# A change to a kernel

A Trainium2 kernel in raw Bass. Each change is traced through the code before it is run; then its result is given, and at the end why.

## The inputs

From the reference program:

~~~python
D_MODEL = 1024
BATCH = 1
SEQ = 256
DEPTH = 4
N_MIXERS = 3
HEAD_DIM = 64
N_HEADS = 12
MIX_WIDTH = N_HEADS * HEAD_DIM
N_MEM = 256
N_MEM_HEADS = 4
MEM_WIDTH = N_MEM_HEADS * HEAD_DIM
ROPE_DIM = HEAD_DIM // 4
ROPE_THETA = 500000.0
POS_OFFSET_RANGE = 8192
IDX_HEADS = 8
IDX_DIM = 64
TOPK_MAX = 256
QBLOCK_A = 64
DIL_PAIRS = ((128, 1), (512, 4), (2048, 16))
B_GROUP_HEADS = 4
B_V_DIM = MIX_WIDTH // B_GROUP_HEADS
MOBA_BLOCK = 256
MOBA_TOPK = 3
QBLOCK_C = 16
D_FF = -(-8 * D_MODEL // (3 * 256)) * 256
ALPHA = (2 * DEPTH) ** 0.25
BETA = (8 * DEPTH) ** -0.25
LN_EPS = 1e-5
WIDTH_A = 3 * MIX_WIDTH + IDX_HEADS * IDX_DIM + IDX_HEADS + IDX_DIM + MEM_WIDTH
WIDTH_BC = 3 * MIX_WIDTH + MEM_WIDTH
DEPTH_2 = 2
RW_HEADS = 8
RW_HEAD = 64
RW_DIM = RW_HEADS * RW_HEAD
RW_LORA_W = 64
RW_LORA_A = 64
RW_LORA_G = 128
RW_SPLITS = [RW_DIM, 2 * RW_DIM, 3 * RW_DIM, 3 * RW_DIM + RW_LORA_W,
             3 * RW_DIM + RW_LORA_W + RW_LORA_A]
SG_GROUPS = 4
SG_CHUNK = 128
def setup_inputs(seed=0):
    out = dict(first_inputs(seed))
    for name, value in second_inputs(seed + 1).items():
        if name != "x":
            out[name + "_2"] = value
    return out
def setup_inputs(seed=0):
    import zlib
    import numpy as np
    out = dict(_drawn_inputs(seed))
    spreads = {}
    factors = {'mem_ln_g': 8.0,
     'mem_ln_b': 5.239,
     'idx_kn_g': 6.04,
     'idx_kn_b': 8.0,
     'rw_w2_2': 8.0,
     'rw_a0_2': 2.786,
     'rw_k_k_2': 6.945,
     'rw_k_a_2': 4.851,
     'rw_gn_g_2': 8.0,
     'rw_gn_b_2': 8.0,
     'sg_ln_g_2': 8.0,
     'sg_ln_b_2': 8.0,
     'mla_q_norm_2': 8.0,
     'mla_kv_norm_2': 8.0,
     'moe_b_group_2': 8.0,
     'moe_b_expert_2': 8.0}
    for name, (base, spread) in spreads.items():
        noise = np.random.default_rng([zlib.crc32(name.encode()), seed]).standard_normal(out[name].shape)
        drawn = base * np.exp(spread * noise) if base else spread * noise
        out[name] = jnp.asarray(drawn.astype(out[name].dtype))
    for name, factor in factors.items():
        out[name] = (out[name] * factor).astype(out[name].dtype)
    return out
~~~

## The kernel

This version passes the check below. Parts that the changes do not touch are left out, as marked.

~~~python
import math
from contextlib import ExitStack, contextmanager
import numpy as np
import concourse.bass as bass
from concourse import mybir
ALU = mybir.AluOpType
ACT = mybir.ActivationFunctionType
AX = mybir.AxisListType
F32 = mybir.dt.float32
I32 = mybir.dt.int32
U32 = mybir.dt.uint32
P = 128
D = 1024
SEQ = 256
NT = SEQ // P
# ... lines 16 to 109 left out
class Tally:
# ... lines 111 to 114 left out
    def skip(self, k=1):
        self.n += k
    def next(self, k=1):
        self.n += k
        return self.value()
# ... lines 120 to 141 left out
def build(nc, A, out):
    ctx = ExitStack()
    with ctx:
# ... lines 145 to 157 left out
        arena = ctx.enter_context(nc.sbuf_tensor("arena", [P, ARENA], F32))
# ... lines 159 to 210 left out
        PAIR = GATE + 768
# ... lines 212 to 215 left out
        spreadT = at(PAIR + 2560, NT, P)
        pair_y = at(PAIR + 2816, D)
# ... lines 218 to 273 left out
        lin = psum("lin", 4)
# ... lines 275 to 280 left out
        tr_full, tr_done = sem("tr_full"), sem("tr_done")
# ... lines 282 to 295 left out
        pair_out, combined, y_added = sem("pair_out"), sem("combined"), sem("y_added")
# ... lines 297 to 488 left out
        def _(pe):
# ... lines 490 to 492 left out
            t_tr = Tally(tr_done, ahead=2)
# ... lines 494 to 501 left out
            t_y = Tally(y_added)
            t_taken = Tally(y_taken)
            t_selected, t_out = Tally(selected), Tally(pair_out)
# ... lines 505 to 515 left out
            def hold(loads):
                full[place[0] % RING].skip(16 * loads)
                place[0] += 1
            def mm(o, lhsT, rhs, start=True, stop=True):
                return nc.tensor.matmul(o, lhsT, rhs, start=start, stop=stop)
# ... lines 521 to 607 left out
            def transposes(pieces, free_slots=0):
                b = tr_items[0] % 2
                tr_items[0] += 1
                if t_tr.due():
                    pe.wait_ge(tr_done, t_tr.value())
# ... lines 613 to 629 left out
            def await_transposes():
                pe.wait_ge(tr_done, tr_items[0])
# ... lines 632 to 951 left out
                pe.wait_ge(ya_done, 1)
                transposes([p_ab[:, 0, b * P:(b + 1) * P] for b in range(4)])
                for t in range(NT):
                    transposes([p_ab[:, t, 2304 + b * P:2304 + (b + 1) * P] for b in range(4)])
                await_transposes()
                def last_rows():
                    pe.wait_ge(ya_done, 2)
                    transposes([p_ab[:, 1, b * P:(b + 1) * P] for b in range(4)], 2)
                    await_transposes()
                pe.wait_ge(y_read, NT)
                output_linear(mixT, 0, last_rows)
            def mla():
                linear_by_tile(xT, D, MLA_IN, lambda: x_columns(1, 1))
                hold(3)
                pe.wait_ge(vec_for_pe, t_vec.next())
                for b0 in range(0, 4, 2):
                    transposes([mla_p[:, t, (b0 + b) * P:(b0 + b + 1) * P] for b in range(2) for t in range(NT)], 1 if b0 == 0 else 0)
                await_transposes()
                linear(latentT[:, 0:2, :], 256, MLA_HEADS * 96)
                linear(latentT[:, 2:4, :], 256, MLA_HEADS * P)
                pe.wait_ge(vec_for_pe, t_vec.next())
                q_src = lambda t, b: mla_qn[:, t, 2 * b:2 * b + 2, :].rearrange("p h d -> p (h d)")
                k_src = lambda t, b: mla_kn[t][:, 2 * b:2 * b + 2, :].rearrange("p h d -> p (h d)")
                for src in (q_src, k_src):
                    for b0 in range(0, 8, 2):
                        transposes([src(t, b0 + b) for b in range(2) for t in range(NT)])
                transposes([mla_kpe[:, t, :, :].rearrange("p a b -> p (a b)") for t in range(NT)])
                for b0 in range(0, 8, 2):
                    transposes([mla_qpe[:, t, 2 * (b0 + b):2 * (b0 + b) + 2, :, :].rearrange("p h a b -> p (h a b)")
                                for b in range(2) for t in range(NT)])
                await_transposes()
                pairs = []
                for b in range(MLA_HEADS // 2):
                    both = [slice(64 * e, 64 * e + 64) for e in range(2)]
                    qpe = mlaT[:, 17 + b, :] if b < 4 else mlaT_more[:, b - 4, :]
                    pairs.append(([[(mlaT[r, b, :], mlaT[r, 8 + b, :]), (qpe[r, :], mlaT[r, 16, :])] for r in both],
                                  [[mla_kv[:, k, 2 * b + e, 64:128] for k in range(NT)] for e in range(2)], True))
                first = attend_pairs(pairs)
                output_linear(mixT, stored={b: first + 1 + b for b in range(KD)})
            def memory_attention(free_slots):
                even_lin()
                linear_columns(memT, 2, lambda: x_columns(1, free_slots))
                linear(memT, D, D)
                await_transposes()
                linear_columns(xT, 2)
                pe.wait_ge(proj_done, t_proj.n + 2)
                attend([([[(xa_qT[:, 2 * h + b, :], xa_kT[:, 2 * h + b, :]) for b in range(2)]],
                         [(2 * h + b, 0, P, [xa_v[:, k, 256 * h + P * b:256 * h + P * b + P] for k in range(NT)]) for b in range(2)])
                        for h in range(XA_HEADS)])
                pe.wait_ge(pv_done, t_pv.n + 2)
                output_linear(mixT)
            def moe(layer):
                await_transposes()
                s = slot(5)
                w = ring[:, s, 0:KD * 36].rearrange("p (k n) -> p k n", k=KD)
                for t in range(NT):
                    if t == 1:
                        x_columns(1, 1)
                        await_transposes()
                    o = sco[:, 0, t * 64:t * 64 + 36]
                    for k in range(KD):
                        mm(o, xT[:, k, t * P:(t + 1) * P], w[:, k, :], start=k == 0, stop=False)
                    last = mm(o, ring[:, s, router_const("one")], ring[:, s, 512:548], start=False)
                last.then_inc(pe_for_vec, 1)
                pe.wait_ge(vec_for_pe, t_vec.next())
                earlier, every = ring[:, s, router_const("earlier")], ring[:, s, router_const("all")]
                mm(sco[:, 1, 0:COLUMNS], earlier, chosen[:, 0, :])
                mm(sco[:, 1, 64:64 + COLUMNS], every, chosen[:, 0, :], stop=False)
                mm(sco[:, 1, 64:64 + COLUMNS], earlier, chosen[:, 1, :], start=False)
                mm(sco[:, 1, 128:128 + COLUMNS], every, chosen[:, 0, :], stop=False)
                mm(sco[:, 1, 128:128 + COLUMNS], every, chosen[:, 1, :], start=False).then_inc(slots_used, 1)
                banks = [tr_items[0] % 2, 1 - tr_items[0] % 2]
                t_columns = Tally(tr_done)
                t_columns.skip(tr_items[0])
                expert_rows = [slice(0, PLACES), slice(PLACES, 2 * PLACES)]
                def gather():
                    pe.wait_ge(selected, t_selected.next())
                    for half in range(2):
                        for k in range(4):
                            for t in range(NT):
# ... lines 1032 to 1043 stand in the diff
                for s in range(RING):
                    per[full[s]] = 16
                t_y.skip(NT)
                with rounds(pe, PAIRS, per):
                    pe.wait_ge(tr_done, t_columns.next(2))
                    for gate_or_up in range(2):
                        for half in range(2):
                            both = [ring[:, slot(), :].rearrange("p (k n) -> p k n", k=4) for _ in range(2)]
                            for k in range(4):
                                for r, wk in zip(expert_rows, both):
                                    last = mm(sco[r, gate_or_up, :], rowsT[:, 4 * half + k, r], wk[:, k, :],
# ... lines 1055 to 1061 stand in the diff
                        for f in range(2):
# ... lines 1063 to 1073 stand in the diff
                            for n in range(2):
                                for r, wd in zip(expert_rows, both):
                                    last = mm(lin[r, n, :], pair_hT[:, 2 * half + f, r], wd[:, f, n * 512:(n + 1) * 512],
                                              start=half + f == 0, stop=half + f == 2)
                                    if f + n == 2:
                                        last.then_inc(slots_used, 1)
# ... lines 1080 to 1088 stand in the diff
                pe.wait_ge(overflow_known, layer + 1)
                overflow = pe.value_load(ints[0:1, 16 + layer:17 + layer], min_val=0, max_val=1)
                t_loaded, t_hidden, t_added = Tally(rest_loaded[layer]), Tally(rest_hidden[layer]), Tally(rest_added[layer])
                with pe.If(overflow):
                    pe.wait_ge(y_added, t_y.value())
                    with rounds(pe, EXPERTS, {t_loaded: 96, t_hidden: 4, t_added: 1}):
                        pe.wait_ge(rest_loaded[layer], t_loaded.next(96))
                        for f in range(4):
                            for slots, lo in (((0, 1), 0), ((2, 3), SEQ)):
                                for k in range(KD):
                                    wk = ring[:, slots[k // 4], :].rearrange("p (k n) -> p k n", k=4)
                                    last = mm(sco[:, 0, lo:lo + SEQ], wk[:, k % 4, f * P:(f + 1) * P], xT[:, k, :],
                                              start=k == 0, stop=k == KD - 1)
                            last.then_inc(rest_gate_up[layer], 1)
                            pe.wait_ge(rest_hidden[layer], t_hidden.next())
                        pe.wait_ge(rest_added[layer], t_added.next())
                        for f in range(4):
                            wd = ring[:, 4 + f // 2, :].rearrange("p (k n) -> p k n", k=2)
                            for t in range(NT):
                                for n in range(2):
                                    last = mm(lin[:, 2 * t + n, :], rest_hT[:, f, t * P:(t + 1) * P], wd[:, f % 2, n * 512:(n + 1) * 512],
                                              start=f == 0, stop=f == 3)
                        last.then_inc(rest_output[layer], 1)
            pe.wait_ge(x_loaded, 16 * 2)
            for t in range(NT):
                for b in range(0, KD, 4):
                    transposes([x[:, t, (b + j) * P:(b + j + 1) * P] for j in range(4)])
            for layer in range(FIRST_LAYERS):
                kind = kind_of(layer)
                proj = projA if kind == 0 else projBC
                width = WIDTH_A if kind == 0 else WIDTH_BC
                await_transposes()
                if layer == 0:
                    linear(xT, D, width)
                    hold(2)
                    memory_columns()
                    await_transposes()
                    linear(memT, D, 512)
                else:
                    linear_by_tile(xT, D, width, lambda: x_columns(1, 1))
                pe.wait_ge(proj_done, t_proj.n + 2)
                qm = width - MEM_HEADS * DH
                for t in range(1):
                    transposes([proj[:, t2, qm + b * P:qm + (b + 1) * P] for b in range(2) for t2 in range(NT)])
                    transposes([mkv[:, t2, b * P:(b + 1) * P] for b in range(2) for t2 in range(NT)])
                if kind < 2:
                    hold(2 if kind == 0 else 1)
                pe.wait_ge(rope_done, t_rope.next())
                for b0 in range(0, 12, 2):
                    transposes([proj[:, t, (b0 + b) * P:(b0 + b + 1) * P] for b in range(2) for t in range(NT)],
                               1 if b0 == 0 and kind == 0 else 0)
                if kind == 0:
                    for b0 in range(0, 4, 2):
                        transposes([proj[:, t, 2304 + (b0 + b) * P:2304 + (b0 + b + 1) * P] for b in range(2) for t in range(NT)])
                    transposes([ki2[:, t, :, :].rearrange("p a d -> p (a d)") for t in range(NT)])
                await_transposes()
                if kind == 0:
                    for t in range(NT):
                        for h in range(0, IDX_HEADS, 4):
                            for step in range(2):
                                for o in range(2):
                                    if step == 0:
                                        if t_dots.due():
                                            pe.wait_ge(dots_done, t_dots.value())
                                    r = slice(64 * o, 64 * o + 64)
                                    last = mm(sco[:, o, step * SEQ:(step + 1) * SEQ], qkT[r, 12 + h // 2 + step, t * P:(t + 1) * P], qkT[r, 16, :])
                                    if step == 1:
                                        last.then_inc(dots_full, 1)
                    pe.wait_ge(dots_done, t_dots.n + 2)
                pairs, mem_pairs = first_block_pairs(kind, proj)
                t_taken.skip(NT)
                if kind == 1:
                    attend_pairs(mem_pairs)
                    pe.wait_ge(pair_stored, pairs_done[0])
                    attend(first_block_units(kind, proj))
                    pe.wait_ge(pv_done, t_pv.n + 2)
                    output_linear(mixT, 1)
                else:
                    first = attend_pairs(mem_pairs + pairs)
                    output_linear(mixT, 0, order=(0, 1, 2, 3, 6, 7, 4, 5),
# ... lines 1169 to 1176 left out
                t_taken.skip(NT)
                hold(2)
            for layer in range(SECOND_LAYERS):
# ... lines 1180 to 1184 left out
                t_taken.skip(NT)
# ... lines 1186 to 1193 left out
                t_taken.skip(NT)
# ... lines 1195 to 1200 left out
        def _(act):
# ... lines 1202 to 1221 left out
            def evacuate_transposes(dst, rows=P, scale=1.0):
# ... lines 1223 to 1227 left out
                nc.scalar.activation(dst, trp[0:rows, b, 0:n].rearrange("p (a b) -> p a b", a=shape[1]),
                                     ACT.Copy, scale=scale).then_inc(tr_done, 1)
# ... lines 1230 to 1288 left out
            def ffn():
                for u in range(FFN_UNITS):
# ... lines 1291 to 1298 left out
                    if u < FFN_UNITS - FFN_HELD:
                        used.skip(1)
                used.skip(FFN_HELD)
            def mixer_ab():
# ... lines 1303 to 1353 left out
                used.skip(4 + 4 + 1 + 6 + 2)
# ... lines 1355 to 1374 left out
            def mla():
                even_lin()
                evacuate_linear(D, MLA_IN, mla_p)
                used.skip(1)
# ... lines 1379 to 1404 left out
            def moe(layer):
                used.skip(1)
# ... lines 1407 to 1416 left out
                def gathered():
                    for half in range(2):
                        act.wait_ge(tr_full, t_tr.next())
                        nc.scalar.activation(rowsT[:, 4 * half:4 * half + 4, :].rearrange("p a b -> p (a b)"), trp[:, banks[half], :],
                                             ACT.Copy).then_inc(tr_done, 1)
                gathered()
                with rounds(act, PAIRS, {t_tr: 4, used: RING}):
                    act.wait_ge(slots_used, used.next(4))
                    nc.scalar.activation(pair_silu, sco[:, 0, :], ACT.Silu).then_inc(silu_done, 1)
                    used.skip(4)
                    act.wait_ge(tr_full, t_tr.next())
                    nc.scalar.activation(pair_hT.rearrange("p a b -> p (a b)"), trp[:, banks[0], :], ACT.Copy).then_inc(tr_done, 1)
                    act.wait_ge(tr_full, t_tr.next())
                    nc.scalar.activation(spreadT.rearrange("p a b -> p (a b)"), trp[:, banks[1], 0:NT * P], ACT.Copy).then_inc(tr_done, 1)
                    gathered()
                    act.wait_ge(slots_used, used.next(4))
                    nc.scalar.activation(pair_y, lin[:, 0:2, :].rearrange("p a b -> p (a b)"), ACT.Copy).then_inc(pair_out, 1)
# ... lines 1434 to 1443 left out
            for layer in range(FIRST_LAYERS):
# ... lines 1445 to 1448 left out
                if layer == 0:
                    used.skip(1)
# ... lines 1451 to 1458 left out
                if kind == 0:
                    used.skip(1)
# ... lines 1461 to 1468 left out
                if kind == 1:
                    attend_pairs(mem_pairs)
                    attend(4, 3, lambda h: 3 * (h + 1) // 2, 0)
                    used.skip(1)
                else:
                    attend_pairs(mem_pairs + [True] * (HEADS // 2))
                used.skip(4 + 1)
# ... lines 1476 to 1480 left out
                used.skip(1)
                columns(xT)
            for layer in range(SECOND_LAYERS):
# ... lines 1484 to 1487 left out
                used.skip(4 + 1)
                tile_columns(xT, 0)
                if layer == 0:
                    used.skip(1)
# ... lines 1492 to 1494 left out
                used.skip(4 + 1)
                columns(xT)
                moe(layer)
                used.skip(1)
# ... lines 1499 to 1511 left out
        def _(dve):
# ... lines 1513 to 1523 left out
            t_y = Tally(y_added)
            t_taken = Tally(y_taken)
            t_combined, t_selection = Tally(combined), Tally(selection_used)
# ... lines 1527 to 1532 left out
            def passed(n, loads=1):
# ... lines 1534 to 1536 left out
                used.skip(n)
# ... lines 1538 to 1706 left out
            def mixer_ab():
# ... lines 1708 to 1753 left out
                t_proj.skip(8)
# ... lines 1755 to 1825 left out
                for t in range(NT):
                    eye = ident[:, :].unsqueeze(1).to_broadcast([P, RW_HEADS, P])
                    for h in range(RW_HEADS):
                        dve.wait_ge(gm_full, t_gm.next())
                        V.tensor_tensor(rw_G[:, h, :], sco[:, h % 2, :], ring[:, const, 0:4 * P], ALU.mult).then_inc(gm_done, 1)
                        t_gm_done.skip(1)
# ... lines 1832 to 1916 left out
            def route():
# ... lines 1918 to 1921 left out
                V.memset(spreadT, 0.0)
                V.memset(pair_y, 0.0).then_inc(pair_out, 1)
# ... lines 1924 to 1937 left out
                    V.tensor_scalar(router[:, t, 8:9], top8[:, t, 0:1], -1.0, None, ALU.mult)
                    ins = V.max_index(ints[:, 8 * t:8 * t + 8], top8[:, t, :], group8[:, t, :])
                ins.then_inc(dve_step, 1)
                dve.wait_ge(dve_step, t_step.next())
                for t in tiles:
                    ins = V.tensor_copy(router[:, t, 0:1], ints[:, 8 * t:8 * t + 1])
                ins.then_inc(dve_step, 1)
                dve.wait_ge(dve_step, t_step.next())
                for t in tiles:
                    ins = V.tensor_scalar(group_hot[:, t, :], numbers[:, 0:GROUPS], router[:, t, 0:1], 1.0, ALU.is_equal, ALU.subtract)
                ins.then_inc(dve_step, 1)
                dve.wait_ge(dve_step, t_step.next())
                ins = V.tensor_scalar(group_hot, group_hot, -MASKED, None, ALU.mult)
                ins.then_inc(dve_step, 1)
                dve.wait_ge(dve_step, t_step.next())
                for t in tiles:
                    ins = V.tensor_tensor(picked[:, t, :, :], logits36[:, t, GROUPS:36].rearrange("p (g e) -> p g e", g=GROUPS),
                                          spread(group_hot[:, t, :], PER_GROUP), ALU.add)
                ins.then_inc(dve_step, 1)
                dve.wait_ge(dve_step, t_step.next())
                experts = [picked[:, t, :, :].rearrange("p g e -> p (g e)") for t in tiles]
                for t in tiles:
                    ins = V.max(top8[:, t, :], experts[t])
                ins.then_inc(dve_step, 1)
                dve.wait_ge(dve_step, t_step.next())
                for t in tiles:
                    ins = V.max_index(ints[:, 8 * t:8 * t + 8], top8[:, t, :], experts[t])
                ins.then_inc(dve_step, 1)
                dve.wait_ge(dve_step, t_step.next())
                for t in tiles:
                    ins = V.tensor_copy(router[:, t, 0:2], ints[:, 8 * t:8 * t + 2])
                ins.then_inc(dve_step, 1)
                for t in tiles:
                    ins = V.tensor_tensor(router[:, t, 10:11], top8[:, t, 1:2], top8[:, t, 0:1], ALU.subtract)
                ins.then_inc(vec_for_act, 1)
                dve.wait_ge(dve_step, t_step.next())
                for t in tiles:
                    ins = V.tensor_scalar(chosen[:, t, 0:EXPERTS], numbers, router[:, t, 0:1], None, ALU.is_equal)
                ins.then_inc(dve_step, 1)
                dve.wait_ge(dve_step, t_step.next())
                for t in tiles:
                    ins = V.scalar_tensor_tensor(chosen[:, t, 0:EXPERTS], numbers, router[:, t, 1:2], chosen[:, t, 0:EXPERTS], ALU.is_equal, ALU.add)
                ins.then_inc(vec_for_pe, 1)
                dve.wait_ge(act_for_vec, t_act.next())
                e2, total, norm, first, second = [router[:, :, c:c + 1] for c in (11, 9, 12, 13, 14)]
                for t in tiles:
                    ins = V.scalar_tensor_tensor(norm[:, t, :], e2[:, t, :], 1.0, total[:, t, :], ALU.add, ALU.mult)
                ins.then_inc(dve_step, 1)
                dve.wait_ge(dve_step, t_step.next())
                for t in tiles:
                    ins = V.reciprocal(first[:, t, :], norm[:, t, :])
                ins.then_inc(dve_step, 1)
                dve.wait_ge(dve_step, t_step.next())
                for t in tiles:
                    ins = V.tensor_tensor(second[:, t, :], first[:, t, :], e2[:, t, :], ALU.mult)
                ins.then_inc(dve_step, 1)
                dve.wait_ge(dve_step, t_step.next())
                for t in tiles:
                    V.tensor_scalar(hot[:, t, :], numbers, router[:, t, 0:1], first[:, t, :], ALU.is_equal, ALU.mult)
                    ins = V.tensor_scalar(gates[:, t, 0:EXPERTS], numbers, router[:, t, 1:2], second[:, t, :], ALU.is_equal, ALU.mult)
                ins.then_inc(dve_step, 1)
                dve.wait_ge(dve_step, t_step.next())
                for t in tiles:
                    V.tensor_tensor(gates[:, t, 0:EXPERTS], gates[:, t, 0:EXPERTS], hot[:, t, :], ALU.add)
                dve.wait_ge(slots_used, used.n)
                V.tensor_reduce(most[:, 0:1], sco[:, 1, 128:128 + EXPERTS], AX.X, ALU.max)
                for t in range(NT):
                    ins = V.tensor_copy(place_of[:, t, :], sco[:, 1, 64 * t:64 * t + COLUMNS])
                ins.then_inc(dve_step, 1)
                dve.wait_ge(dve_step, t_step.next())
            def check_overflow(layer):
                V.tensor_scalar(ints[0:1, 16 + layer:17 + layer], most[0:1, 0:1], float(PLACES), None, ALU.is_gt).then_inc(overflow_known, 1)
            def moe(layer):
                route()
                def select(first):
                    for dst, weight in ((gathering, chosen), (gated, gates)):
                        for t in range(NT):
                            for j in range(2):
                                column = bass.ds(first + j, 1)
                                ins = V.tensor_scalar(dst[:, t, PLACES * j:PLACES * j + PLACES], places, place_of[:, t, column],
# ... lines 2018 to 2024 stand in the diff
                                        ALU.add).then_inc(y_added, 1)
                select(0)
                check_overflow(layer)
                for t in range(NT):
                    V.tensor_scalar(moe_sum[:, t, :], x[:, t, :], ALPHA_2, None, ALU.mult).then_inc(y_added, 1)
                with rounds(dve, PAIRS, {t_silu: 1, used: RING, t_combined: 2, t_y: 2, t_selection: 1}) as i:
                    dve.wait_ge(silu_done, t_silu.next())
                    dve.wait_ge(slots_used, used.next(8))
                    V.tensor_tensor(pair_h, pair_silu, sco[:, 1, :], ALU.mult).then_inc(h_done, 1)
                    used.skip(4)
                    add_combined()
                    dve.wait_ge(selection_used, t_selection.next())
                    select(i * 2 + 2)
                used.skip(-EXPERTS * 6)
                passed(EXPERTS * 6)
                add_combined()
                dve.wait_ge(y_added, t_y.next(2))
                overflow = dve.value_load(ints[0:1, 16 + layer:17 + layer], min_val=0, max_val=1)
                t_rest_silu, t_output, t_added = Tally(rest_silu[layer]), Tally(rest_output[layer]), Tally(rest_added[layer])
                with dve.If(overflow):
                    for t in range(NT):
                        ins = V.scalar_tensor_tensor(late_gates[:, t, :], place_of[:, t, 0:EXPERTS], float(PLACES), gates[:, t, 0:EXPERTS], ALU.is_ge, ALU.mult)
                    ins.then_inc(rest_added[layer], 1)
                    with rounds(dve, EXPERTS, {t_rest_silu: 4, t_output: 1, t_added: 1}) as i:
                        for f in range(4):
                            dve.wait_ge(rest_silu[layer], t_rest_silu.next())
                            V.tensor_tensor(rest_hT[:, f, :], silu_g[:, 0, :], sco[:, 0, SEQ:2 * SEQ], ALU.mult).then_inc(rest_hidden[layer], 1)
                        dve.wait_ge(rest_output[layer], t_output.next())
                        dve.wait_ge(rest_added[layer], t_added.next())
                        for t in range(NT):
                            ins = V.scalar_tensor_tensor(moe_sum[:, t, :], lin[:, 2 * t:2 * t + 2, :].rearrange("p a b -> p (a b)"),
                                                         late_gates[:, t, bass.ds(i, 1)], moe_sum[:, t, :], ALU.mult, ALU.add)
                        ins.then_inc(rest_added[layer], 1)
                    dve.wait_ge(rest_added[layer], t_added.next())
                s = own_slot(2)
                for t in range(NT):
                    normalise(moe_sum, t, s, x)
            V.memset(ones[:, :], 1.0).then_inc(dve_step, 1)
            dve.wait_ge(dve_step, t_step.next())
            dve.wait_ge(input_loaded, 16 * 4)
            dve.wait_ge(pool_step, 1)
            passed(2 * len(chunks_of(WIDTH_A)))
            s = own_slot(2)
            for t in range(NT):
                normalise(memrows, t, s)
            V.tensor_copy(pos_f, ints[:, 0:NT].bitcast(I32)).then_inc(dve_step, 1)
            dve.wait_ge(dve_step, t_step.next())
            for t in range(NT):
                V.tensor_scalar(small[:, 96 + 8 * t:104 + 8 * t], inv_freq, pos_f[:, t:t + 1], None, ALU.mult)
                last = V.tensor_scalar(small[:, 112 + 8 * t:120 + 8 * t], inv_freq, pos_f[:, t:t + 1], None, ALU.mult)
            last.then_inc(dve_step, 1)
            dve.wait_ge(dve_step, t_step.next())
            ROUND = 1.5 * 2.0 ** 23
            TURN = (6.28125, 0.0019340515136718750, 1.2556659146180184e-06)
            whole = [rope_tmp[:, 0, 0:16], rope_tmp[:, 0, 16:32]]
            V.tensor_scalar(whole[0], small[:, 96:112], 1 / (2 * math.pi), 0.25, ALU.mult, ALU.add).then_inc(dve_step, 1)
            dve.wait_ge(dve_step, t_step.next())
            V.tensor_scalar(whole[0], whole[0], ROUND, None, ALU.add).then_inc(dve_step, 1)
            dve.wait_ge(dve_step, t_step.next())
            V.tensor_scalar(whole[1], small[:, 112:128], 1 / (2 * math.pi), ROUND, ALU.mult, ALU.add).then_inc(dve_step, 1)
            dve.wait_ge(dve_step, t_step.next())
            V.tensor_scalar(rope_tmp[:, 0, 0:32], rope_tmp[:, 0, 0:32], ROUND, None, ALU.subtract).then_inc(dve_step, 1)
            dve.wait_ge(dve_step, t_step.next())
            for c in TURN:
                V.scalar_tensor_tensor(small[:, 96:128], rope_tmp[:, 0, 0:32], -c, small[:, 96:128], ALU.mult, ALU.add).then_inc(dve_step, 1)
                dve.wait_ge(dve_step, t_step.next())
            V.tensor_scalar(small[:, 96:112], small[:, 96:112], math.pi / 2, None, ALU.add).then_inc(dve_step, 1)
            dve.wait_ge(dve_step, t_step.next())
            V.tensor_scalar(small[:, 96:128], small[:, 96:128], 3.1415925, -3.1415925, ALU.min, ALU.max).then_inc(vec_for_act, 1)
            dve.wait_ge(act_for_vec, t_act.next())
            for layer in range(FIRST_LAYERS):
                kind = kind_of(layer)
                proj = projA if kind == 0 else projBC
                width = WIDTH_A if kind == 0 else WIDTH_BC
                n_chunks = len(chunks_of(width))
                dve.wait_ge(proj_done, t_proj.next(n_chunks + 1))
                passed(2 if layer == 0 else 2 * n_chunks)
                for t in range(NT):
                    last = rotate(proj[:, t, 0:2 * MIX].rearrange("p (h d) -> p h d", d=DH), rope_cos[:, t, :], rope_sin[:, t, :], ROPE_HALF)
                    if kind == 0:
                        last.then_inc(dve_step, 1)
                        dve.wait_ge(dve_step, t_step.next())
                        last = rotate(proj[:, t, 2304:2816].rearrange("p (h d) -> p h d", d=DH), rope_cos[:, t, :], rope_sin[:, t, :], ROPE_HALF)
                    if t < NT - 1 or kind == 0:
                        last.then_inc(dve_step, 1)
                        dve.wait_ge(dve_step, t_step.next())
                if kind == 0:
# ... lines 2112 to 2149 left out
            for layer in range(SECOND_LAYERS):
# ... lines 2151 to 2159 left out
                t_proj.skip(2 + 4)
# ... lines 2161 to 2188 left out
~~~

## The check

Each version is built for the chip and then run in the instruction-level simulator with its race detector on. The run must end, and the outputs must be finite and agree with the reference within bounds. A version can fail by a data race, a semaphore race, a deadlock, NaN or inf, wrong values, a read of memory that it has not written, or a refusal by the build. The simulator fills memory that was never written with NaN and refuses most reads of bytes that still belong to an earlier tile.

## Change 1, to the kernel above

~~~diff
--- before.py
+++ after.py
@@ -1032,12 +1032,10 @@
                                 last = mm(trp[:, banks[half], k * P:(k + 1) * P], moe_x[:, t, half, k, :], gathering[:, t, :],
                                           start=t == 0, stop=t == NT - 1)
                         last.then_inc(tr_full, 1)
-                def combine():
-                    pe.wait_ge(pair_out, t_out.next())
-                    for t in range(NT):
-                        for n in range(2):
-                            last = mm(lin[:, 2 * (1 - t) + n, :], spreadT[:, t, :], pair_y[:, n * 512:(n + 1) * 512])
-                        last.then_inc(combined, 1)
+                def combine(t):
+                    for n in range(2):
+                        last = mm(lin[:, 2 * (1 - t) + n, :], spreadT[:, t, :], pair_y[:, n * 512:(n + 1) * 512])
+                    last.then_inc(combined, 1)
                 pe.wait_ge(x_ordered, layer + 1)
                 gather()
                 per = {t_selected: 1, t_columns: 4, t_h: 1, t_y: 2, t_out: 1}
@@ -1055,7 +1053,8 @@
                                               start=half + k == 0, stop=half == 1 and k == 3)
                                     if k == 3:
                                         last.then_inc(slots_used, 1)
-                    combine()
+                    pe.wait_ge(pair_out, t_out.next())
+                    combine(1)
                     pe.wait_ge(h_done, t_h.next())
                     for half in range(2):
                         every_second = pair_h[:, half * 256:(half + 1) * 256].rearrange("p (f k) -> p k f", k=2)
@@ -1063,11 +1062,12 @@
                             b = 2 * half + f
                             last = nc.tensor.transpose(trp[:, banks[0], b * P:(b + 1) * P], every_second[:, f, :], ident[:, :])
                     last.then_inc(tr_full, 1)
+                    combine(0)
                     for t in range(NT):
                         last = nc.tensor.transpose(trp[:, banks[1], t * P:(t + 1) * P], gated[:, t, :], ident[:, :])
                     last.then_inc(tr_full, 1)
-                    pe.wait_ge(y_added, t_y.next(2))
-                    pe.wait_ge(tr_done, t_columns.next(2))
+                    pe.wait_ge(y_added, t_y.next())
+                    pe.wait_ge(tr_done, t_columns.next())
                     for half in range(2):
                         both = [ring[:, slot(), :].rearrange("p (k n) -> p k n", k=2) for _ in range(2)]
                         for f in range(2):
@@ -1080,9 +1080,13 @@
                                     elif half + f + n == 0 and r == expert_rows[0]:
                                         last.then_inc(selection_used, 1)
                         if half == 0:
+                            pe.wait_ge(tr_done, t_columns.next())
                             gather()
+                    t_y.skip(1)
                 place[0] += (PAIRS - 1) * RING
-                combine()
+                pe.wait_ge(pair_out, t_out.next())
+                combine(1)
+                combine(0)
                 t_y.skip(NT)
                 tr_items[0] += 4 * PAIRS + 2
                 t_tr.skip(4 * PAIRS + 2)
@@ -2018,7 +2022,7 @@
                                                       weight[:, t, column], ALU.is_equal, ALU.mult)
                     ins.then_inc(selected, 1)
                 def add_combined():
-                    for t in range(NT):
+                    for t in (1, 0):
                         dve.wait_ge(combined, t_combined.next())
                         dve.wait_ge(y_added, t_y.next())
                         V.tensor_tensor(moe_sum[:, t, :], moe_sum[:, t, :], lin[:, 2 * (1 - t):2 * (1 - t) + 2, :].rearrange("p a b -> p (a b)"),
~~~

### Trace

1. The diff, hunk by hunk.
 - `combine()` becomes `combine(t)`: it loses its `pair_out` wait and writes `lin` banks 2(1-t) and 2(1-t)+1 from `spreadT[:, t, :]` and `pair_y`, with one `combined` increment per call.
 - After gate/up, PE waits on `pair_out` and runs `combine(1)`.
 - `combine(0)` moves between the `pair_h` transposes (`trp` bank `banks[0]`) and the `gated` transposes (`banks[1]`). The waits on `y_added` and `tr_done` shrink from two to one.
 - The second `tr_done` step moves in front of `gather()`, followed later by `t_y.skip(1)`. The tail runs `combine(1)` then `combine(0)`.
 - DVE's `add_combined` visits t = 1 then t = 0.

2. Counts per PE round. `t_columns` takes 2 + 1 + 1 = 4, equal to `t_columns: 4`. `t_y` takes 1 + 1 = 2, equal to `t_y: 2`. `t_out` takes 1. `combined` rises by 2 per round and by 2 in the tail, and DVE takes the same numbers. These tallies balance.

3. Do `combined` values pair with the right banks? The first increment follows `combine(1)`, banks 0 and 1. DVE's first trip has t = 1 and reads `lin[:, 0:2, :]`. The second follows `combine(0)`, banks 2 and 3, and DVE reads `lin[:, 2:4, :]`. The pairing holds in the first, middle and last rounds.

4. Could the down projection overwrite banks 0 and 1 while DVE reads them? With B as the `y_added` total at entry, PE has skipped NT, so round 0 waits for B+3. The scalings give B+1 and B+2, and the t = 1 add gives B+3. Round 1 waits for B+5, again the t = 1 add. That wait protects both banks. DVE may still read banks 2 and 3 during the down projection, but those are different banks.

5. Could a later `combine(0)` overwrite banks 2 and 3 before the t = 0 add has read them? PE's direct wait on that add is gone. `gather()` waits for `selected`, though, whose increment sits on the last instruction of `select(i * 2 + 2)`, issued by DVE after `add_combined()`. The Trainium skill's PSUM page calls the VectorE queue strict FIFO, and its VectorE page says the next op starts after the pipeline drains unless it is not held, so the semaphore must carry completion. The passing code relies on such a last increment to cover earlier writes: `gates` is added without an increment and the later `place_of` copy is awaited. By that use `selected` covers the t = 0 read, in the last round too, before the tail's `combine(0)`.

6. `trp` and the copies. At the round start `t_columns.next(2)` covers both gathered reads, so both banks are free for the transposes. ACT copies `pair_hT` first, then `spreadT`; one step of `tr_done` therefore proves `pair_hT`, enough for the down matmuls. The second step comes before `gather()` rewrites either bank.

7. Does ACT overwrite `spreadT` while `combine(0)` reads it? ACT's `spreadT` copy waits for the second `tr_full`, incremented by a `gated` transpose issued after `combine(0)`. MATMULs complete in program order, so the read is over. `pair_y` is rewritten only after four down-projection `slots_used` increments, later still. In round 0 both buffers come from the DVE memsets announced by `pair_out`; the second memset's increment follows both.

8. Could a cycle form? PE's `combine(1)` needs only `pair_out`; DVE's `h_done` needs `silu_done` and eight `slots_used`, both before it. DVE then waits for `combined` twice, and `combine(0)` needs only `h_done`. `selection_used` comes from the first down matmul, which needs the t = 1 add and the `pair_hT` copy. `select` then releases `gather`. No edge points backwards.

9. DVE's reordered adds against `y_added`. The scaling loop still runs t = 0 then t = 1: `V.tensor_scalar(moe_sum[:, t, :], x[:, t, :], ALPHA_2, ...).then_inc(y_added, 1)`. B+1 means `moe_sum[:, 0, :]` is scaled; B+2 means `moe_sum[:, 1, :]` is. In round 0 `add_combined` first takes t = 1 and waits with `t_y.next()` for B+1. The add then reads and writes `moe_sum[:, 1, :]`, whose writer announces B+2. Before the change t = 0 took B+1 and t = 1 took B+2, which matched.

10. Does another wait order that scaling before the add? Between them DVE waits on `silu_done`, `slots_used` and `combined`. `silu_done` comes from ACT after PE's gate matmuls. PE reached them through `selected`, incremented by `select(0)`, before the scalings. `combine(1)` needs `pair_out`, from the memsets. It stands before PE's wait on `h_done`, so the increment on the `pair_h` product, which would cover the scaling, does not flow back either. `overflow_known` also precedes the scalings. No printed semaphore path closes the gap.

11. Does DVE's own order suffice? The VectorE page says DRAIN does not make a same-engine read-after-write safe; it also measured that one intervening DVE op removes the stale read. Here the `pair_h` product intervenes, so values likely stay right. That is timing rather than a semaphore edge, and the printed DVE code places `dve_step` waits between dependent ops.

12. Later rounds: round 1 waits for B+3 before the t = 1 add, exactly the previous t = 1 add, and B+4 before t = 0. A middle round r waits for B+2r+1 and B+2r+2, both matching. The final `t_y.next(2)` covers both tail adds. Only the first pair of adds in each `moe` call is mismatched.

13. Forecast: the PE side appears closed, with banks 2 and 3 protected through `selected`. The unmatched access is round 0's t = 1 add, which nothing orders after the scaling of `moe_sum[:, 1, :]`. A race report on that SBUF region is expected first. A pass remains possible if the detector credits the second increment already present when the wait is met, or credits the intervening DVE instruction.

Verdict before the run: it fails with a data race (chance of passing: 33 in 100).

### Result

The version failed with a data race.

~~~text
RaceCondition: Single-core race (core 0)
READ(arena) without proper synchronization with prior op WRITE(arena) which is DVE instruction #1025, but this READ is only synchronized with DVE instructions through #1024.
Prior Instruction I-10813 : DVE TensorScalarPtr out=[dt.float32@arena_set+3072:[[25056, 128], [1, 1024]]] in=[dt.float32@x_set+1024:[[2048, 128], [1, 1024]], 1.4142135623730951] op0=AluOpType.mult reverse0=False op1=AluOpType.bypass reverse1=False apply_transpose=False is_tensor_scalar_addr=False is_scalar_tensor_tensor=False is_tensor_tensor_scan=False negate_second_output=False  update:S[y_added]++1
Current Instruction I-10834 : DVE TensorTensor wait:S[y_added]>=R[DVE_tmp_10830] out=[dt.float32@arena_set+3072:[[25056, 128], [1, 1024]]] in=[dt.float32@arena_set+3072:[[25056, 128], [1, 1024]], dt.float32@lin_set:[[2048, 128], [1, 1024]]] op=AluOpType.add  update:S[y_added]++1
~~~

## Trying a fix

Step 9 found this fault. Write #1025 is the scaling of `moe_sum[:, 1, :]` (`arena_set+3072`), announced by B+2. The current `TensorTensor` is round 0's t = 1 add; its `y_added` wait for B+1 reaches only #1024, the t = 0 scaling. Scaling must follow the adds' order.

~~~diff
--- before.py
+++ after.py
@@ -2030,5 +2030,5 @@
                 select(0)
                 check_overflow(layer)
-                for t in range(NT):
+                for t in (1, 0):
                     V.tensor_scalar(moe_sum[:, t, :], x[:, t, :], ALPHA_2, None, ALU.mult).then_inc(y_added, 1)
                 with rounds(dve, PAIRS, {t_silu: 1, used: RING, t_combined: 2, t_y: 2, t_selection: 1}) as i:
~~~

With the scalings in order 1, 0, B+1 announces `moe_sum[:, 1, :]` and B+2 announces `moe_sum[:, 0, :]`, so each round 0 add waits for its own writer. No count changes, and PE's wait for B+3 still means the t = 1 add. The remaining risk is a hidden race on `lin` banks 2 and 3, whose protection goes through `selected`; the message counts DVE instructions as a prefix, which supports that protection. Chance of passing: 88 in 100.

The patched version passed the check.

The patched version passed in the simulator and was not run on a chip. The patch cures the fault for the check: each round 0 add now waits for the value its own scaling announces. It adds no wait, changes no count and gives up no part of the change. A wait for both scalings before the rounds would likely do too, with more order than needed. The pass does not prove the change's hunks one by one.

## Why change 1 failed

The rule comes from the code and the message: with no explicit drain between the two, the checker credits a DVE write only through a semaphore value that a wait asks for, even when the reader is also DVE. A counted value names the write at that place in program order, whichever half the reader wants. Before the change the scalings and `add_combined` both ran 0 then 1, so each add's wait covered its own scaling.

On a chip the result is not expected to suffer: the `pair_h` product stands between the scalings and the first add, and the VectorE page's measurement found that one intervening DVE op removed the stale read.

On a chip. Only the checker objects to this; by the code and the pages no harm to the result on a chip follows (not run).

The trace in hindsight. The forecast before the run was right. Steps 9 and 10 decided it, and they hold: the first add's wait stops one value short of its writer, and no other printed edge closes the gap. The result settles step 13's doubt: the checker credited neither an increment already present nor the intervening DVE instruction. The patched version keeps the rest of the change and passed, in the simulator only. Step 5's reading, that `selected` covers the t = 0 read through a later increment on the same engine, drew no objection. No second fault showed.

To carry over. When a change reverses the order in which a loop consumes a counted semaphore, check that each wait asks for at least the value that the write of the half it reads announces, including the initialising writes before the first round, even when producer and consumer share the Vector engine.
